# A change to a kernel

A Trainium2 kernel in raw Bass. Each change is traced through the code before it is run; then its result is given, and at the end why.

## The inputs

From the reference program:

~~~python
D_MODEL = 1024
BATCH = 1
SEQ = 256
DEPTH = 2
GRID_W = 64
CTX_LEN = 256
N_EVEN = (DEPTH + 1) // 2
N_ODD = DEPTH // 2
EPS = 1e-6
ROPE_HEAD_DIM = 64
ROPE_FREQS = ROPE_HEAD_DIM // 4
ROPE_BASE = 10000.0
SC_WIDTH = D_MODEL // 2
DA_HEADS = 4
DA_HEAD_DIM = ROPE_HEAD_DIM
DA_V_DIM = 2 * DA_HEAD_DIM
DA_QK_WIDTH = DA_HEADS * 2 * DA_HEAD_DIM
DA_WIDTH = DA_HEADS * DA_V_DIM
Q_BLOCK = 128
EVEN_SPLITS = (SC_WIDTH, 2 * SC_WIDTH, 3 * SC_WIDTH, 3 * SC_WIDTH + DA_QK_WIDTH, 3 * SC_WIDTH + 2 * DA_QK_WIDTH)
EVEN_IN = 3 * SC_WIDTH + 2 * DA_QK_WIDTH + DA_WIDTH
EVEN_OUT = SC_WIDTH + DA_WIDTH
POOL_WINDOWS = (2, 4, 8, 16)
POOL_RADII = tuple(w // 2 for w in POOL_WINDOWS)
POOL_GROUPS = 4
POOL_WIDTH = D_MODEL // 2
POOL_GROUP_DIM = POOL_WIDTH // POOL_GROUPS
RET_HEADS = 4
RET_QK_DIM = ROPE_HEAD_DIM
RET_V_DIM = 2 * RET_QK_DIM
RET_QK_WIDTH = RET_HEADS * RET_QK_DIM
RET_WIDTH = RET_HEADS * RET_V_DIM
RET_CHUNK = 128
ODD_OUT = POOL_WIDTH + RET_WIDTH
CHUNK = 64
def setup_inputs(seed=0):
    out = dict(first_inputs(seed))
    for name, value in second_inputs(seed + 1).items():
        if name != "x":
            out[name + "_2"] = value
    return out
def setup_inputs(seed=0):
    import zlib
    import numpy as np
    out = dict(_drawn_inputs(seed))
    spreads = {}
    factors = {'da_q_norm': 8.0,
     'da_k_norm': 8.0,
     'da_lq1': 8.0,
     'da_lk1': 8.0,
     'da_lq2': 8.0,
     'da_lk2': 8.0,
     'da_subln_g': 5.304,
     'pool_scale': 5.709,
     'ret_gn_g': 8.0,
     'ffn_conv_b': 8.0,
     'gdn_norm_w_2': 8.0,
     'hgrn_lb_logits_2': 8.0,
     'hgrn_norm_w_2': 8.0,
     'gla_w_gk2_2': 3.185,
     'gla_b_gk_2': 8.0,
     'gla_norm_w_2': 22.282}
    for name, (base, spread) in spreads.items():
        noise = np.random.default_rng([zlib.crc32(name.encode()), seed]).standard_normal(out[name].shape)
        drawn = base * np.exp(spread * noise) if base else spread * noise
        out[name] = __import__('jax').numpy.asarray(drawn.astype(out[name].dtype))
    for name, factor in factors.items():
        out[name] = (out[name] * factor).astype(out[name].dtype)
    return out
~~~

## The kernel

This version passes the check below. Parts that the changes do not touch are left out, as marked.

~~~python
import math
from contextlib import ExitStack, contextmanager
import numpy as np
import concourse.bass as bass
from concourse import mybir
from concourse.alu_op_type import AluOpType as ALU
F32 = mybir.dt.float32
F32R = mybir.dt.float32r
U32 = mybir.dt.uint32
ACT = mybir.ActivationFunctionType
AX_X = mybir.AxisListType.X
P = 128
D = 1024
KC = D // P
T = 256
TC = T // P
FF = 2816
FC = FF // P
EPS = 1e-6
LN_EPS = 1e-5
LAM_INIT = 0.8 - 0.6 * math.exp(-0.3 * 0)
DN_ALPHA = 8 ** 0.25
# ... lines 23 to 28 stand in the diff
NSUB = P // SUB
FIRST_LEVEL = 4
MOD_TILES = 16
MOD_LATER = 32 + 48
SHARED = 24
EV_OUT_MODS = 5
HR = 4
HG = 8
GDN_TILES = ([("k", h) for h in range(8)] + [("z", h) for h in range(6)] + [("q", h) for h in range(4)] + [("z", 6)]
# ... lines 38 to 62 left out
class Signal:
    def __init__(self, sem, ahead=0):
        self.sem, self.ahead, self.tally = sem, ahead, {}
# ... lines 66 to 70 left out
    def inc(self, by=1):
        self._of("sent")[1] += by
        return self.sem, by
    def sent(self):
        return self.sem, self._value("sent") + self.ahead
    def due(self, who, n=1):
        self._of(who)[1] += n
        return self.sem, self._value(who) + self.ahead
    def free(self, who, n=1):
        self._of(who)[1] += n
        return self.sem, self._value(who)
    def seen(self, who, back=0):
        return self.sem, self._value(who) + self.ahead - back
# ... lines 84 to 94 left out
def build(nc, a, out, stop=None):
    with ExitStack() as ctx:
# ... lines 97 to 101 left out
        def signal(name, ahead=0):
            s = Signal(ctx.enter_context(nc.semaphore(name)), ahead)
            signals.append(s)
            return s
        raw = sb("raw", [P, SLOTS, KC, P])
        w_hi = sb("w_hi", [P, SLOTS, KC, P], F32R)
        w_lo = sb("w_lo", [P, SLOTS, KC, P], F32R)
        with nc.sbuf_tensor("Xr", [P, KC, 2 * T], F32R) as Xr:
            pass
        X = sb("X", [P, KC, 2 * T])
        M = sb("M", [P, KC, T])
        R = sb("R", [P, 8, 512])
        W = sb("W", [P, 8, 512])
# ... lines 115 to 119 left out
        with nc.sbuf_tensor("mod_product", [P, D], F32) as mod_product:
# ... lines 121 to 134 left out
        with nc.sbuf_tensor("Pj", [P, 24, 2 * T], F32) as Pj:
            pass
        Fs = sb("Fs", [P, 24, 2 * T], F32R)
        with nc.sbuf_tensor("Hn", [P, 2 * KC, 2 * T], F32) as Hn:
            pass
        Xs = sb("Xs", [P, 2 * KC, 2 * T], F32R)
        hid = Fs[:, 0:22, :].rearrange("p c t -> p (c t)").rearrange("p (a c t) -> p a c t", a=2, t=T)
# ... lines 142 to 148 left out
        mod_places = [(Hn if j < 8 else Pj)[:, 2 * (j % 8):2 * (j % 8) + 2, :].rearrange("p c t -> p (c t)") for j in range(MOD_TILES)]
        x_scaled = [Pj[:, 16 + m, :] for m in range(KC)]
        c_rows = M[:, :, :].rearrange("p c t -> p (c t)").rearrange("p (s d) -> p s d", s=2)
        gb = psum("gb", [P, BANKS, 512])
        mb = psum("mb", [P, 3, 512])
        sbank = psum("sbank", [P, 512])
        free_banks = [mb[:, 2, :], sbank[:, :]]
        score_banks = [mb[:, 0, :], mb[:, 1, :], mb[:, 2, :], sbank[:, :]]
        vec_in = signal("vec_in")
        x_in = [signal(f"x_in{g}") for g in range(4)]
        mod_first = [signal(f"mod_first{g}") for g in range(MOD_TILES // 2)]
        mod_out = signal("mod_out")
        mod_kept = signal("mod_kept")
        const_made = signal("const_made")
        consts_rest = signal("consts_rest")
        later_consts = signal("later_consts")
        c_rows_in = signal("c_rows_in")
        c_rows_ready = signal("c_rows_ready")
# ... lines 167 to 172 stand in the diff
        loaded = [signal(f"loaded{s}") for s in range(SLOTS)]
        hi_ready = signal("hi_ready")
        lo_ready = signal("lo_ready")
        gemm_out = signal("gemm_out")
        gemm_taken = signal("gemm_taken", BANKS)
        dve_step = signal("dve_step")
        act_step = signal("act_step")
        stored = signal("stored")
# ... lines 181 to 261 left out
        gate_lo = signal("gate_lo")
        spans = signal("spans")
        spans_exp = signal("spans_exp")
        level_rows = signal("level_rows")
        low_ones = signal("low_ones")
        low_rank = signal("low_rank")
        low_kept = signal("low_kept")
        low_out = signal("low_out")
        block = ctx.enter_context(nc.Block())
# ... lines 271 to 277 stand in the diff
            plan = plan[:[p[0] for p in plan].index(stop) + 1]
        runs, kinds = [], []
        for name, n, kind in plan:
            if kind == "split":
                if not kinds or kinds[-1] == "raw":
                    runs.append(0)
                runs[-1] += n
            kinds += [kind] * n
        @block.sync
        def _(sp):
            def mod_pair(g):
                to = (Hn if g < 4 else Pj)[:, 4 * (g % 4):4 * (g % 4) + 4, :].rearrange("p c t -> p (c t)").rearrange("p (a n) -> p a n", a=2)
                sp.dma_start(to, a["mod"][2 * g:2 * g + 2].rearrange("a p n -> p a n")).then_inc(*mod_first[g].inc(16))
            sp.dma_start(vec[:, :], a["vec"]).then_inc(*vec_in.inc(16))
            mod_pair(0)
            mod_pair(1)
            for g in range(2, MOD_TILES // 2):
                mod_pair(g)
                if g < 6:
                    rows = slice(2 * (g - 2), 2 * (g - 1))
                    sp.dma_start(X[:, rows, :], a["x"][:, rows, :]).then_inc(*x_in[g - 2].inc(16))
            start = 0
            for name, first, n, kind in [(name, *run, kind) for name, n, kind in plan for run in ORDER.get(name, ((0, n),))]:
                down = name.startswith("down")
                src = a[name]
                def load(chunk, part, slot, after):
                    if after is not None:
                        sp.wait_ge(after[0].sem, after[1])
                    blocks = PARTS[part] if down else KC
                    of = src[chunk] if isinstance(chunk, int) else src[bass.ds(chunk, 1)].rearrange("a p n -> p (a n)")
                    sp.dma_start(raw[:, slot, 0:blocks, :].rearrange("p k n -> p (k n)"),
                                 of[:, part * KC * P:(part * KC + blocks) * P]).then_inc(loaded[slot].sem, 16)
                def used(g):
# ... lines 311 to 316 stand in the diff
                    start += n
                    continue
                per = 12 if down else SLOTS
                peel = 0 if start >= SLOTS and kinds[start - 1] == kinds[start] else per
                for t in range(peel):
                    load(t // 3 if down else first + t, t % 3 if down else 0, t % SLOTS, used(start + t - SLOTS))
                with sp.Fori(0, (n - peel) // per) as i:
                    for u in range(per):
                        g, t = start + peel + u - SLOTS, peel + u
                        by, count = used(g)
                        load(i * 4 + t // 3 if down else i * per + (first + t), t % 3 if down else 0, u % SLOTS, (by, i * per + count))
# ... lines 328 to 333 left out
        def pool_levels(pool):
# ... lines 335 to 337 left out
            same, upper, part = (X[:, r, T + P:2 * T] for r in range(3))
# ... lines 339 to 357 left out
        def _(pool):
# ... lines 359 to 366 left out
            for i, s in enumerate(s for s in signals if s.ahead):
                nc.gpsimd.memset(credit[:, i:i + 1], 0.0).then_inc(s.sem, s.ahead)
            def load(t, u):
                pool.dma_start(mod_ring[u], (a["mod_later"][t] if isinstance(t, int) else a["mod_later"][bass.ds(t, 1)].rearrange("a p n -> p (a n)"))).then_inc(mod_loaded[u].sem, 16)
# ... lines 371 to 415 left out
        class Ahead:
            def __init__(self, n):
                self.n, self.runs, self.left, self.at = n, list(runs), 0, 0
            def begin(self):
                self.left, self.at = self.runs.pop(0), 0
            def next(self):
                slot = (self.at + self.n) % SLOTS if self.left > self.n else None
                self.at += 1
                self.left -= 1
                return slot
# ... lines 426 to 428 left out
        ahead = {"act": Ahead(SLOTS), "dve": Ahead(AHEAD)}
        def split_hi(act, slot, fresh=False):
            if slot is None:
                return
            act.wait_ge(*loaded[slot].due("act", 16))
            if not fresh:
                act.wait_ge(*gemm_out.seen("act"))
            nc.scalar.activation(w_hi[:, slot], raw[:, slot], ACT.Identity).then_inc(*hi_ready.inc())
        def split_lo(dve, slot):
            if slot is None:
# ... lines 439 to 452 stand in the diff
        def act_tile(act, tiles=1, wait=False):
            for _ in range(tiles):
                here = gemm_out.due("act")
                if wait:
                    act.wait_ge(*here)
                split_hi(act, ahead["act"].next())
        def dve_tile(dve, tiles=1):
            for _ in range(tiles):
                split_lo(dve, ahead["dve"].next())
        def dve_pass(dve, tiles):
            with repeat(dve, tiles // SLOTS, *dve_counts):
                dve_tile(dve, SLOTS)
                gemm_out.due("dve", SLOTS)
                gemm_taken.due("dve", SLOTS)
            ahead["dve"].skip(tiles - SLOTS)
        def pe_block(to, w_slot, k, x_hi, x_lo, start, stop):
            nc.tensor.matmul(to, w_hi[:, w_slot, k, :], x_hi, start=start, stop=False)
            nc.tensor.matmul(to, w_hi[:, w_slot, k, :], x_lo, start=False, stop=False)
            return nc.tensor.matmul(to, w_lo[:, w_slot, k, :], x_hi, start=False, stop=stop)
        def pe_group(pe, first, n, ready, order=tuple(range(KC))):
            for u in range(first, first + AHEAD):
                pe.wait_ge(*lo_ready.due("pe"))
                pe.wait_ge(*gemm_taken.free("pe"))
            for k in order:
                ready(k)
                for u in range(first, first + AHEAD):
                    last = pe_block(gb[:, u % BANKS, 0:n], u % SLOTS, k, Xs[:, k, 0:n], Xs[:, KC + k, 0:n], k == order[0], k == order[-1])
                    if k == order[-1]:
                        last.then_inc(*gemm_out.inc())
        def pe_features(pe, tiles, n, ready=None):
            def tile(u):
                pe.wait_ge(*lo_ready.due("pe"))
                pe.wait_ge(*gemm_taken.free("pe"))
                for k in range(KC):
                    last = pe_block(gb[:, u % BANKS, 0:n], u % SLOTS, k, Xs[:, k, 0:n], Xs[:, KC + k, 0:n], k == 0, k == KC - 1)
                last.then_inc(*gemm_out.inc())
            peel = SLOTS if ready or tiles == SLOTS else 0
            if ready:
                pe_group(pe, 0, n, ready)
            for u in range(AHEAD if ready else 0, peel):
                tile(u)
            if tiles > peel:
                with repeat(pe, (tiles - peel) // SLOTS, (gemm_out, "sent", SLOTS), (gemm_taken, "pe", SLOTS), (lo_ready, "pe", SLOTS)):
                    for u in range(SLOTS):
                        tile(u)
        def pe_tokens(pe, tiles, n):
            with repeat(pe, tiles // SLOTS, (gemm_out, "sent", SLOTS), (gemm_taken, "pe", SLOTS), (lo_ready, "pe", SLOTS)):
                for u in range(0, SLOTS, 2):
                    pe.wait_ge(*lo_ready.due("pe", 2))
                    pe.wait_ge(*gemm_taken.free("pe", 2))
                    per = n // P // 2
                    for t in range(n // P):
                        to = gb[:, u + t // per, (t % per) * T:(t % per + 1) * T].rearrange("p (a c) -> p a c", a=2)
                        cols = slice(t * P, (t + 1) * P)
# ... lines 507 to 511 left out
                    last.then_inc(*gemm_out.inc(2))
# ... lines 513 to 517 left out
        def pe_stats(pe, n, layer_norm):
            pe.wait_ge(*sums_kept.due("pe"))
            if layer_norm:
                nc.tensor.matmul(mb[:, 2, 0:T], ones[:, :], x_sum, start=True, stop=False)
            nc.tensor.matmul(sbank[:, 0:n], ones[:, :], sq_sum(n), start=True, stop=False)
            if layer_norm:
                pe.wait_ge(*gemm_taken.seen("pe"))
                nc.tensor.matmul(mb[:, 2, 0:T], ones[:, :], X[:, KC - 1, 0:T], start=False, stop=True).then_inc(*mean_done.inc())
            pe.wait_ge(*sq_ready.due("pe", KC))
            nc.tensor.matmul(sbank[:, 0:n], ones[:, :], squares_at(KC - 1, n), start=False, stop=True).then_inc(*sum_done.inc())
        def pe_warm(pe, n):
            for _ in range(n):
                nc.tensor.matmul(mb[:, 0, :], ones[:, :], vec[:, 0:512], start=True, stop=True)
        def pe_out(pe, n, ready, layer_norm=False, warm=5, order=tuple(range(KC))):
            pe_group(pe, 0, n, ready, order)
            for m in range(AHEAD, KC):
                pe.wait_ge(*lo_ready.due("pe"))
                pe.wait_ge(*gemm_taken.free("pe"))
                for k in range(KC):
                    last = pe_block(gb[:, m % BANKS, 0:n], m % SLOTS, k, Xs[:, k, 0:n], Xs[:, KC + k, 0:n], k == 0, k == KC - 1)
# ... lines 538 to 566 stand in the diff
                nc.scalar.preload_act_table_set(name)
                table["now"] = name
        LN_EXP, SILU = "natural_log_exp_and_others", "silu_and_others"
        def act_squares(act, n, tiles):
            use_table(LN_EXP)
            for m in range(KC):
                act_tile(act, tiles) if tiles > 0 else gemm_out.due("act", -tiles)
                act.wait_ge(*gemm_taken.due("act"))
                if m > 2:
                    act.wait_ge(*sq_added.due("act"))
                nc.scalar.activation(squares_at(m, n) if m else sq_sum(n), X[:, m, 0:n], ACT.Square, scale=1 / 32).then_inc(*sq_ready.inc())
            sq_added.due("act")
        def normed_tile(m, n):
            return W[:, 4 + m % 4, :] if n > T else work[:, m, :]
        def act_rms(act, layer, norm, n):
            act.wait_ge(*sum_done.due("act_sum"))
            alink(act, nc.scalar.activation(W[:, 2, 0:n], sbank[:, 0:n], ACT.Ln, bias=eps[:, 0:1]))
# ... lines 584 to 593 left out
        def dve_split(dve, src, k, n, sig):
            link(dve, nc.vector.tensor_copy(Xs[:, k, 0:n], src))
            nc.vector.tensor_tensor(Xs[:, KC + k, 0:n], src, Xs[:, k, 0:n], ALU.subtract).then_inc(*sig.inc())
        def dve_rms(dve, n):
            sum_done.due("dve_sum")
            dve.wait_ge(*rstd_ready.due("dve"))
            def norm(m):
                if m >= 4 and n > T:
                    dve.wait_ge(*h_ready.sent())
                nc.vector.tensor_tensor(normed_tile(m, n)[:, 0:n], X[:, m, 0:n], W[:, 3, 0:n], ALU.mult).then_inc(*normed.inc())
            norm(0)
            norm(1)
            for m in range(KC):
# ... lines 607 to 609 left out
                if n == T:
                    nc.vector.tensor_tensor(Xs[:, KC + m, 0:T], work[:, m, :], Xs[:, m, 0:T], ALU.subtract).then_inc(*h_ready.inc())
                else:
                    dve_split(dve, normed_tile(m, n)[:, 0:n], m, n, h_ready)
        def pe_h(pe):
            def ready(k):
                pe.wait_ge(*h_ready.due("pe"))
            return ready
# ... lines 618 to 623 left out
        def dve_ln(dve, split=True):
# ... lines 625 to 627 left out
            def centre(m):
                nc.vector.tensor_tensor(work[:, m, :], X[:, m, 0:T], W[:, 2, T:2 * T], ALU.subtract).then_inc(*centred.inc())
# ... lines 630 to 636 left out
            nc.vector.tensor_tensor(W[:, 3, 0:T], sbank[:, 0:T], W[:, 2, 0:T], ALU.subtract).then_inc(*moments.inc())
# ... lines 638 to 640 left out
            for m in range(KC):
# ... lines 642 to 646 left out
                if split:
                    nc.vector.tensor_tensor(Xs[:, KC + m, 0:T], X[:, m, 0:T], Xs[:, m, 0:T], ALU.subtract).then_inc(*h_ready.inc())
        def act_ln(act, which, i, split=True):
# ... lines 650 to 652 left out
            for m in range(KC):
                act.wait_ge(*normed.due("act"))
                gain = dict(bias=vcol(f"{which}_b", KC * i + m), scale=vcol(f"{which}_g", KC * i + m))
                if split:
                    nc.scalar.activation(Xs[:, m, 0:T], work[:, m, :], ACT.Identity, **gain)
                nc.scalar.activation(X[:, m, 0:T], work[:, m, :], ACT.Identity, **gain).then_inc(*affine.inc())
        def dve_sums(dve, m, n, layer_norm):
# ... lines 660 to 662 left out
            dve.wait_ge(*gemm_taken.seen("dve"))
            if layer_norm:
                if m > 1:
                    dve.wait_ge(*x_added.sent())
                nc.vector.tensor_tensor(x_sum, X[:, 0, 0:T] if m == 1 else x_sum, X[:, m, 0:T], ALU.add).then_inc(*x_added.inc())
            if m > 1:
                dve.wait_ge(*sq_added.sent())
            dve.wait_ge(*sq_ready.seen("dve"))
            nc.vector.tensor_tensor(sq_sum(n), sq_sum(n), squares_at(m, n), ALU.add).then_inc(*sq_added.inc())
            if m == KC - 2:
                dve.wait_ge(*sq_added.sent())
# ... lines 674 to 680 stand in the diff
                if tiles > 0:
                    dve_tile(dve, max(tiles - 1, 1))
                dve.wait_ge(*gemm_out.due("dve", abs(tiles)))
                gemm_taken.due("dve")
                if layer is None:
# ... lines 686 to 694 stand in the diff
                            last.then_inc(*dve_step.inc())
                last.then_inc(*gemm_taken.inc())
                if stats:
                    dve_sums(dve, m, stats, layer is None)
                if tiles > 1:
                    dve_tile(dve)
        def dve_ffn(dve, layer, n, split=True, mods=None):
            conv = layer is not None
            def pair(i):
                for u in range(2):
                    j = i * 2 + u
                    ab, bb = gb[:, 2 * u, 0:n], gb[:, 2 * u + 1, 0:n]
                    dve_tile(dve)
                    here = gemm_out.due("dve")
                    if conv:
                        dve.wait_ge(*here)
                        at = lambda c: vec[:, bass.ds(i * 2 + (u + c), 1)] if not isinstance(i, int) else vec[:, j + c:j + c + 1]
                        tap = [at(VC["ffn_conv"] + 66 * layer + 22 * t) for t in range(3)]
# ... lines 713 to 722 left out
                    dve.wait_ge(*gemm_out.due("dve"))
# ... lines 724 to 727 left out
                    if split:
                        link(dve, nc.vector.tensor_tensor(g, g, bb, ALU.mult))
                        link(dve, nc.vector.tensor_copy(hid[:, 0, jj, :], g))
                        nc.vector.tensor_tensor(hid[:, 1, jj, :], g, hid[:, 0, jj, :], ALU.subtract).then_inc(*gemm_taken.inc(2))
                    else:
                        nc.vector.tensor_tensor(Pj[:, jj, 0:n], g, bb, ALU.mult).then_inc(*gemm_taken.inc(2))
# ... lines 734 to 744 left out
        def act_ffn(act, layer, n, split=True):
            conv = layer is not None
            use_table(SILU)
            def pair():
                for u in range(2):
                    act_tile(act, 1, wait=not conv)
                    if conv:
                        act.wait_ge(*conv_done.due("act"))
                    src = W[:, 6 + u, 0:n] if conv else gb[:, 2 * u, 0:n]
                    nc.scalar.activation(W[:, 4 + u, 0:n], src, ACT.Silu).then_inc(*silu_done.inc())
# ... lines 755 to 762 left out
        def act_keep(act, chunks, to, src, func=ACT.Identity):
            if func == ACT.Silu:
                use_table(SILU)
            with repeat(act, chunks // BANKS, *act_counts, (gemm_taken, "sent", BANKS)) as i:
                for u in range(BANKS):
                    act_tile(act, 1, wait=True)
                    gemm_taken.due("act")
                    nc.scalar.activation(to(i * BANKS + u), src(gb[:, u, :]), func).then_inc(*gemm_taken.inc())
            ahead["act"].skip(chunks - BANKS)
        def act_keep_tokens(act, tiles, n, to):
            per = n // P // 2
            with repeat(act, tiles // BANKS, *act_counts, (gemm_taken, "sent", BANKS)) as i:
                for u in range(0, BANKS, 2):
                    act_tile(act, 2, wait=True)
                    gemm_taken.due("act", 2)
                    for b in range(2):
                        nc.scalar.activation(to(i * 2 + u // 2)[:, b * per:(b + 1) * per, :],
                                             gb[:, u + b, 0:per * T].rearrange("p (t n) -> p t n", n=T), ACT.Identity).then_inc(*gemm_taken.inc())
# ... lines 781 to 786 left out
        def gn_sums(pe, count, parts=1, banks=score_banks, start=True):
# ... lines 788 to 797 left out
        def gn_roots(act, items, out=0, parts=1, banks=score_banks, floor=eps[:, 0:1]):
# ... lines 799 to 803 left out
            def hi(i):
                src, _, gate = items[i]
                y = src if gate is None else gate
                act.wait_ge(*gn_y.due("act"))
                nc.scalar.activation(gn_rows(i, y, out), y, ACT.Identity).then_inc(*gn_hi.inc())
# ... lines 809 to 815 left out
        def gn_dve_out(dve, items, parts=1, out=0):
            n = 2 * T // parts
            def gated(i):
                dve.wait_ge(*gn_sq.due("dve"))
                src, gains, gate = items[i]
                if gate is None:
                    nc.vector.tensor_scalar(src, src, gains[0], None, ALU.mult).then_inc(*dve_step.inc())
# ... lines 823 to 827 left out
            def apply(i):
                src, gains, gate = items[i]
# ... lines 830 to 838 left out
            def lo(i):
                src, _, gate = items[i]
                y = src if gate is None else gate
                dve.wait_ge(*gn_hi.due("dve"))
                nc.vector.tensor_tensor(gn_rows(i, y, KC + out), y, gn_rows(i, y, out), ALU.subtract).then_inc(*gn_applied.inc())
# ... lines 844 to 852 left out
        def rope_pe(pe, src, i, wait):
            wait()
            pe.wait_ge(*roped.free("pe"))
            nc.tensor.matmul(free_banks[i % 2][:, 0:T], swap[:, :], src[:, 0:T], start=True, stop=True).then_inc(*turned.inc())
        def rope_dve(dve, src, i):
            dve.wait_ge(*turned.due("dve"))
            dve.wait_ge(*roped.sent())
            nc.vector.tensor_tensor(W[:, 2, 0:T], src[:, 0:T], rope_cos[:, :], ALU.mult).then_inc(*dve_step.inc())
            link(dve, nc.vector.tensor_tensor(W[:, 2, T:2 * T], free_banks[i % 2][:, 0:T], rope_sin[:, :], ALU.mult))
            nc.vector.tensor_tensor(src[:, 0:T], W[:, 2, 0:T], W[:, 2, T:2 * T], ALU.add).then_inc(*roped.inc())
# ... lines 863 to 865 left out
        def pe_first(pe):
            pe.wait_ge(*silu_c_ready.due("pe"))
            for j in range(MOD_TILES):
                if j % 2 == 0:
                    pe.wait_ge(*mod_first[j // 2].due("pe", 16))
                if j == 14:
                    sq_ready.due("pe", KC)
                    pe.wait_ge(*sq_added.due("pe", KC - 1))
                    nc.tensor.matmul(sbank[:, :], ones[:, :], sq_sum(2 * T), start=True, stop=True).then_inc(*sum_done.inc())
# ... lines 875 to 886 left out
        def act_first(act):
# ... lines 888 to 891 left out
            def keep(b):
                act.wait_ge(*mod_out.due("act"))
                nc.scalar.activation(mod_row[:, b * 512:(b + 1) * 512], gb[0:2, b, :], ACT.Identity).then_inc(*mod_kept.inc())
            def square(m):
# ... lines 896 to 899 left out
                nc.scalar.activation(first_squares(m), X[:, m, :], ACT.Square, scale=1 / 32).then_inc(*sq_ready.inc())
# ... lines 901 to 926 left out
        def dve_first(dve):
# ... lines 928 to 935 left out
            def scaled(m):
                nc.vector.tensor_tensor(x_scaled[m], X[:, m, :], W[:, 3, :], ALU.mult).then_inc(*normed.inc())
# ... lines 938 to 962 left out
        def dve_mod_tile(dve, at, u):
            dve.wait_ge(*mod_loaded[u].due("dve", 16))
            here = slice(at, at + 1) if isinstance(at, int) else bass.ds(at, 1)
            sums = small[:, 80 + 2 * u:82 + 2 * u]
            product = W[:, 2:4, :].rearrange("p c t -> p (c t)")
            for s in range(2):
                last = nc.vector.tensor_tensor_reduce(mod_ring[u] if s else product, mod_ring[u], c_rows[:, s, :], 1.0, 0.0, ALU.mult, ALU.add,
                                                      sums[:, s:s + 1])
                link(dve, last)
            b = vcol("mod_b", 0, 96)
            nc.vector.tensor_tensor(mod_all[:, here, :], sums.unsqueeze(1), b[:, here].unsqueeze(2).broadcast_to([P, 1, 2]),
                                    ALU.add).then_inc(*mod_used.inc())
# ... lines 975 to 1011 left out
        def pe_even(pe):
            pe.wait_ge(*lam_prod.due("pe"))
            nc.tensor.matmul(mb[:, 2, 0:2], ones[0:64, :], small[0:64, 0:2], start=True, stop=True).then_inc(*lam_sum.inc())
            def norm(s):
                if s < 8:
                    pe.wait_ge(*gn_sq.due("pe"))
                    nc.tensor.matmul(mb[:, s % 2, :], halves[:, :], W[:, 4 + s % 2, :], start=True, stop=True).then_inc(*gn_sum.inc())
                if 2 <= s < 10:
                    rope_pe(pe, Pj[:, s - 2], s - 2, lambda: pe.wait_ge(*gn_applied.due("pe")))
# ... lines 1021 to 1025 left out
            for n in range(4, 8):
                pe.wait_ge(*lo_ready.due("pe"))
                pe.wait_ge(*gemm_taken.free("pe"))
                half(gb[:, n % BANKS, :], n % SLOTS, range(KC)).then_inc(*gemm_out.inc())
                norm(n - 4)
            for u in (0, 2):
                pe.wait_ge(*lo_ready.due("pe", 2))
                pe.wait_ge(*gemm_taken.free("pe", 2))
                for t in range(4):
                    to = gb[:, u + t // 2, (t % 2) * T:(t % 2 + 1) * T].rearrange("p (a c) -> p a c", a=2)
                    cols = slice(t * P, (t + 1) * P)
# ... lines 1037 to 1041 left out
                    if t == 3:
                        last.then_inc(*gemm_out.inc(2))
# ... lines 1044 to 1059 left out
            def mix(u):
                h, b = UNITS[u]
                if b == 0 and h:
                    pe.wait_ge(*gn_sq.seen("pe", -h))
# ... lines 1064 to 1069 left out
            def unit(s):
# ... lines 1071 to 1074 left out
                if s == 0:
                    pe.wait_ge(*roped.seen("pe"))
                    pe.wait_ge(*gemm_taken.seen("pe", 1))
                if s < len(UNITS):
                    score(s)
                if s == 20:
                    for h in range(HR):
                        pe.wait_ge(*gn_sq.due("pe"))
                        nc.tensor.matmul(score_banks[h], ones[:, :], Pj[:, 4 + h, :], start=True, stop=True).then_inc(*gn_sum.inc())
            for n in range(12, 24):
                pe.wait_ge(*lo_ready.due("pe"))
                gemm_taken.free("pe")
                pe.wait_ge(*gemm_taken.seen("pe", 3 if n == 12 else 2))
                half(gb[:, n % 2, :], n % SLOTS, range(0, 4))
                unit(2 * (n - 12))
                half(gb[:, n % 2, :], n % SLOTS, range(4, KC)).then_inc(*gemm_out.inc())
                unit(2 * (n - 12) + 1)
            pe.wait_ge(*gemm_taken.seen("pe"))
            pe_out(pe, 2 * T, lambda k: pe.wait_ge(*mix_ready.due("pe")), warm=7, order=(4, 5, 6, 7, 0, 1, 2, 3))
        def act_even(act):
            act.wait_ge(*lam_sum.due("act"))
            nc.scalar.activation(small[:, 2:4], mb[:, 2, 0:2], ACT.Exp).then_inc(*lam_exp.inc())
# ... lines 1097 to 1100 left out
            def keep(n, bank):
                gemm_taken.due("act")
                act.wait_ge(*gemm_out.due("act"))
                nc.scalar.activation(Pj[:, n, :], gb[:, bank, :], ACT.Identity).then_inc(*gemm_taken.inc())
                split_hi(act, ahead["act"].next())
            def keep_tokens(u):
                gemm_taken.due("act", 2)
                act.wait_ge(*gemm_out.due("act", 2))
                for b in range(2):
                    nc.scalar.activation(Pj[:, 8 + 2 * b:10 + 2 * b, u * P:(u + 2) * P], gb[:, u + b, :].rearrange("p (t n) -> p t n", n=T),
                                         ACT.Identity).then_inc(*gemm_taken.inc())
                for _ in range(2):
                    split_hi(act, ahead["act"].next())
            def square(i):
                nc.scalar.activation(W[:, 4 + i % 2, :], Pj[:, i, :], ACT.Square, scale=1 / 8).then_inc(*gn_sq.inc())
# ... lines 1116 to 1151 left out
            def keep_turned(u):
                n = 2 * T if UNITS[u][1] < 2 else T
                act.wait_ge(*probs_turned.due("act"))
                nc.scalar.activation(turned_of(u)[:, 0:n], mb[:, 2, 0:n], ACT.Identity).then_inc(*probs_kept.inc())
# ... lines 1156 to 1183 left out
        def dve_even(dve):
# ... lines 1185 to 1277 left out
            def lo(i):
                dve.wait_ge(*mix_hi.due("dve"))
                k = (i + HR) % KC
                nc.vector.tensor_tensor(Xs[:, KC + k, :], mix_rows[i], Xs[:, k, :], ALU.subtract).then_inc(*mix_ready.inc())
# ... lines 1282 to 1456 left out
        def pe_gdn(pe, i, ready):
# ... lines 1458 to 1664 left out
            for g in range(4):
                if g % 2 == 0:
                    pe.wait_ge(*act_a.due("pe"))
                bank = gb[:, (2 + g) % 4, :]
# ... lines 1669 to 1677 left out
        def head_items(mixer):
            gain = {"gdn0": vcol("gdn_norm", 0), "gdn1": vcol("gdn_norm", 1), "hgrn": vcol("hgrn_norm")}[mixer]
            first = 2 if mixer in ("gdn0", "gdn1") else 0
            bank = lambda g: gb[:, (first + g) % 4, :].rearrange("p (h t) -> p h t", h=2)
            return [(bank(g), [gain], P2[:, 24 + 2 * g:26 + 2 * g, :]) for g in range(HG // 2)]
        def act_gdn(act, i):
# ... lines 1684 to 1808 left out
            for c, to, bank in ((0, v_new[0], gb), (1, state, mb), (2, v_new[1], gb)):
                for g in range(2):
                    act.wait_ge(*pe_a.due("act"))
                    nc.scalar.activation(to[:, 4 * g:4 * g + 4, :], bank[:, g, :].rearrange("p (h t) -> p h t", h=4), ACT.Identity).then_inc(*act_a.inc())
# ... lines 1813 to 1818 left out
        def dve_gdn(dve, i):
# ... lines 1820 to 1968 left out
            for l in range(FIRST_LEVEL, LEVELS):
                for g in range(4):
                    if l > FIRST_LEVEL:
                        dve.wait_ge(inv_done.sem, inv_base_dve[0] + 4 * (l - 1 - FIRST_LEVEL) + g + 1)
# ... lines 1973 to 1978 left out
                    nc.vector.copy_predicated(pair(inv_T), mask[0], mb[:, g % 2, :].rearrange("p (j t) -> p j t", j=4)).then_inc(*inv_done.inc())
# ... lines 1980 to 2027 left out
        def pe_gla_core(pe, z):
# ... lines 2029 to 2039 left out
            def own_scores(g):
                for h in range(4 * g, 4 * g + 4):
                    for t in range(TC):
                        b = 2 * (h % 4) + t
                        cols = slice(t * P, (t + 1) * P)
# ... lines 2045 to 2047 left out
            def level_scores(u):
                for l in levels_of(z.units[u][1]):
                    pe.wait_ge(*level_rows.due("pe"))
                    bank, keys, queries = score_bank(u, l), key_of(u, l), query_of(u, l)
# ... lines 2052 to 2060 left out
            pe.wait_ge(*gemm_taken.seen("pe"))
            pe.wait_ge(*gate_lo.due("pe"))
            pe.wait_ge(*level_ready.seen("pe") if z.name == "gla" else level_ready.due("pe"))
# ... lines 2064 to 2067 left out
            for u in range(len(z.units)):
                if u < 2:
                    pe.wait_ge(*mixed.due("pe") if u < z.heads // 4 else mixed.seen("pe"))
# ... lines 2071 to 2087 left out
            pe_out(pe, T, lambda k: None if k % 2 else pe.wait_ge(*gn_applied.due("pe")), layer_norm=True)
# ... lines 2089 to 2163 left out
        def act_hgrn(act):
# ... lines 2165 to 2167 left out
            for c in range(KC):
                act_tile(act, 1, wait=True)
                gemm_taken.due("act")
                nc.scalar.activation(z.k[:, c, :], gb[:, c % BANKS, 0:T], ACT.Exp, scale=-1.0).then_inc(*gemm_taken.inc())
# ... lines 2172 to 2178 left out
            for b in range(4):
                nc.scalar.activation(Xs[:, 2 * b:2 * b + 2, T:2 * T], score_banks[b].rearrange("p (a c) -> p a c", a=2), ACT.Identity).then_inc(*gate_hi.inc())
            act_keep_tokens(act, 4, T, lambda i: z.v[:, :, bass.ds((i + 2) * T, T)])
            act_gla_core(act, z)
        def dve_hgrn(dve):
# ... lines 2184 to 2201 left out
            dve.wait_ge(*gemm_taken.seen("dve"))
# ... lines 2203 to 2244 left out
        def act_gla(act):
# ... lines 2246 to 2249 left out
            nc.scalar.activation(gk_T[0:16, :], sbank[0:16, 0:T], ACT.Identity).then_inc(*low_kept.inc())
# ... lines 2251 to 2257 left out
            nc.scalar.activation(Xs[:, 0:4, T:2 * T], M[:, 0:4, :], ACT.Identity).then_inc(*gate_hi.inc())
            act_keep_tokens(act, 4, T, lambda i: z.v[:, :, bass.ds((i + 2) * T, T)])
            act_gla_core(act, z)
        def dve_gla(dve):
# ... lines 2262 to 2269 left out
            nc.vector.scalar_tensor_tensor(out=gate_log32, in0=gate_y, scalar=0.0, in1=gate_log32, op0=ALU.min, op1=ALU.subtract).then_inc(*gate_turned.inc())
            dve.wait_ge(*gate_turned.sent())
            dve.wait_ge(*gate_hi.due("dve"))
            nc.vector.tensor_tensor(Xs[:, KC:KC + 4, T:2 * T], M[:, 0:4, :], Xs[:, 0:4, T:2 * T], ALU.subtract).then_inc(*gate_lo.inc())
            dve_pass(dve, 4)
            dve_gla_core(dve, z)
        names = [p[0] for p in plan]
        second = [(i, m) for i, m in enumerate(("gdn0", "hgrn", "gla", "gdn1"))]
        @block.tensor
        def _(pe):
            pe.wait_ge(*const_made.due("pe", 4))
            pe_first(pe)
# ... lines 2282 to 2297 stand in the diff
            if "ev_in" in names:
                act_even(act)
                act_squares(act, 2 * T, 1)
                act.wait_ge(*mod_ready.due("act"))
# ... lines 2302 to 2311 stand in the diff
                act_odd(act)
                act_squares(act, T, 1)
                act_rms(act, 1, 1, T)
            if "up1" in names:
                act_ffn(act, 1, T)
                for m in range(KC):
                    act_tile(act, 3)
                    gemm_taken.due("act")
            for i, mixer in second:
                if f"{mixer}_in" in names:
                    {"hgrn": act_hgrn, "gla": act_gla}.get(mixer, lambda e: act_gdn(e, i // 3))(act)
                    act_squares(act, T, 1)
                    act_ln(act, "mix", i)
                if f"up_2_{i}" in names:
                    act_ffn(act, None, T)
                    act_squares(act, T, 3)
# ... lines 2328 to 2333 left out
        def _(dve):
# ... lines 2335 to 2337 left out
                                    ALU.mult).then_inc(*lam_prod.inc())
            dve_picks(dve)
            dve_first(dve)
            if "ev_in" in names:
                dve_even(dve)
                dve.wait_ge(*mod_summed.due("dve", 2))
                dve_residual(dve, 0, 2, 2 * T, 1, lambda m: dve_mods(dve, 1 if 1 <= m <= EV_OUT_MODS else 0), stats=2 * T)
                dve.wait_ge(*mod_summed.due("dve", SHARED // 4 - 2))
                dve_mod_done(dve, 0, (1,))
# ... lines 2347 to 2358 stand in the diff
                dve_residual(dve, 1, 2, T, 1, stats=T)
                dve_rms(dve, T)
            if "up1" in names:
                dve_ffn(dve, 1, T)
                dve_residual(dve, 1, 5, T, 3)
                dve.wait_ge(*gemm_taken.seen("dve"))
                for m in range(KC):
                    dve_split(dve, X[:, m, 0:T], m, T, h_ready)
            for i, mixer in second:
                if f"{mixer}_in" in names:
                    {"hgrn": dve_hgrn, "gla": dve_gla}.get(mixer, lambda e: dve_gdn(e, i // 3))(dve)
                    dve_residual(dve, None, 0, T, 1, stats=T)
                    dve_ln(dve)
                if f"up_2_{i}" in names:
                    dve_ffn(dve, None, T)
                    dve_residual(dve, None, 0, T, 3, stats=T)
                    dve_ln(dve, split=i < 3)
def shape_tables():
# ... lines 2377 to 2406 left out
    for g, r in enumerate((1, 2, 4, 8)):
        lo, hi = np.clip(q - r, 0, T), np.clip(q + r + 1, 0, T)
# ... lines 2409 to 2430 left out
    r["od_in"] = tile(np.concatenate([w[:, 512:1536], w[:, 0:512], w[:, 1536:2048]], 1))
# ... lines 2432 to 2479 left out
~~~

## The check

Each version is built for the chip and then run in the instruction-level simulator with its race detector on. The run must end, and the outputs must be finite and agree with the reference within bounds. A version can fail by a data race, a semaphore race, a deadlock, NaN or inf, wrong values, a read of memory that it has not written, or a refusal by the build. The simulator fills memory that was never written with NaN and refuses most reads of bytes that still belong to an earlier tile.

## Change 1, to the kernel above

~~~diff
--- before.py
+++ after.py
@@ -23,6 +23,8 @@
 SLOTS = 4
 AHEAD = SLOTS - 1
 PARTS = (8, 8, 6)
+WIDE = 16
+HI_RING = 10
 BANKS = 4
 LEVELS = 7
 SUB = 16
@@ -167,6 +169,8 @@
         mod_loaded = [signal(f"mod_loaded{s}") for s in range(4)]
         mod_used = signal("mod_used")
         mod_weighted = signal("mod_weighted")
+        hidden_ready = signal("hidden_ready")
+        hidden_hi_ready = signal("hidden_hi_ready")
         mod_summed = signal("mod_summed")
         mix_hi = signal("mix_hi")
         conv_made = signal("conv_made")
@@ -271,7 +275,7 @@
         def vcol(name, i=0, n=1):
             return vec[:, VC[name] + i:VC[name] + i + n]
         plan = [("ev_in", 24, "split"), ("ev_out", 8, "split"), ("up0", 44, "split"),
-                ("down0", 24, "raw"), ("od_in", 16, "split"), ("od_out", 8, "split"), ("up1", 44, "split"), ("down1", 24, "split")]
+                ("down0", WIDE + KC, "split"), ("od_in", 16, "split"), ("od_out", 8, "split"), ("up1", 44, "split"), ("down1", 24, "split")]
         for i, (mixer, n) in enumerate((("gdn0", 32), ("hgrn", 32), ("gla", 24), ("gdn1", 32))):
             plan += [(f"{mixer}_in", n, "split"), (f"{mixer}_out", 8, "split"), (f"up_2_{i}", 44, "split"), (f"down_2_{i}", 24, "split")]
         if stop:
@@ -311,6 +315,18 @@
                     if g < 0:
                         return None
                     return (gemm_out, g + 1) if kinds[g] == "raw" else (lo_ready, kinds[:g + 1].count("split"))
+                if name == "down0":
+                    for t in range(n):
+                        by, count = used(start + t - SLOTS)
+                        sp.wait_ge(by.sem, count)
+                        if t < WIDE:
+                            to, of = raw[:, t % SLOTS], src[:, :, t * P:(t + 1) * P].rearrange("m p n -> p m n")
+                        else:
+                            to = raw[:, t % SLOTS, 0:FC - WIDE, :].rearrange("p k n -> p (k n)")
+                            of = src[t - WIDE, :, WIDE * P:FC * P]
+                        sp.dma_start(to, of).then_inc(loaded[t % SLOTS].sem, 16)
+                    start += n
+                    continue
                 if name in ("ev_in", "gdn0_in", "gdn1_in"):
                     for t in range(n):
                         load(even_chunk(t) if name == "ev_in" else gdn_chunk(t), 0, t % SLOTS, used(start + t - SLOTS))
@@ -439,14 +455,6 @@
                 return
             dve.wait_ge(*hi_ready.due("dve"))
             nc.vector.tensor_tensor(w_lo[:, slot], raw[:, slot], w_hi[:, slot], ALU.subtract).then_inc(*lo_ready.inc())
-        def act_begin(act):
-            ahead["act"].begin()
-            for slot in range(SLOTS):
-                split_hi(act, slot)
-        def dve_begin(dve):
-            ahead["dve"].begin()
-            for slot in range(AHEAD):
-                split_lo(dve, slot)
         act_counts = ((hi_ready, "sent", BANKS), *((loaded[s], "act", 16) for s in range(SLOTS)), (gemm_out, "act", BANKS),
                       (gemm_taken, "act", BANKS))
         dve_counts = ((lo_ready, "sent", BANKS), (hi_ready, "dve", BANKS), (gemm_out, "dve", BANKS), (gemm_taken, "dve", BANKS))
@@ -538,29 +546,67 @@
                 last.then_inc(*gemm_out.inc())
             pe_stats(pe, n, layer_norm)
             pe_warm(pe, warm)
-        def pe_ffn(pe, n, split, stats, layer_norm=False, warm=5):
+        def pe_ffn(pe, n, stats, layer_norm=False, warm=5):
             pe_features(pe, 2 * FC, n, pe_h(pe))
-            if not split:
-                for s in range(SLOTS):
-                    loaded[s].due("pe", 16 * runs[0] // SLOTS)
             for m in range(KC):
                 pe.wait_ge(*gemm_taken.free("pe"))
                 for part, blocks in enumerate(PARTS):
                     slot = (3 * m + part) % SLOTS
-                    pe.wait_ge(*(lo_ready.due("pe") if split else loaded[slot].due("pe", 16)))
+                    pe.wait_ge(*lo_ready.due("pe"))
                     for b in range(blocks):
                         k = KC * part + b
                         if m == 0:
                             pe.wait_ge(*gemm_taken.seen("pe", 2 * FC + 1 - 2 * (k + 1)))
-                        to = gb[:, m % BANKS, 0:n]
-                        if split:
-                            last = pe_block(to, slot, b, hid[:, 0, k, :], hid[:, 1, k, :], k == 0, k == FC - 1)
-                        else:
-                            last = nc.tensor.matmul(to, raw[:, slot, b, :], Pj[:, k, 0:n], start=k == 0, stop=k == FC - 1)
+                        last = pe_block(gb[:, m % BANKS, 0:n], slot, b, hid[:, 0, k, :], hid[:, 1, k, :], k == 0, k == FC - 1)
                     last.then_inc(*gemm_out.inc())
             if stats:
                 pe_stats(pe, stats, layer_norm)
                 pe_warm(pe, warm)
+        down_banks = [mb[:, 0, :], mb[:, 1, :], mb[:, 2, :], sbank[:, :]] + [gb[:, u, :] for u in range(BANKS)]
+        def hidden_hi(k):
+            return Xs[:, k % HI_RING if k < WIDE else HI_RING + k - WIDE, :]
+        def pe_ffn0(pe):
+            pe_features(pe, 2 * FC, 2 * T, pe_h(pe))
+            for k in range(WIDE):
+                pe.wait_ge(*lo_ready.due("pe"))
+                pe.wait_ge(*hidden_ready.due("pe"))
+                for m in range(KC):
+                    if k == 0 and m in (4, 6):
+                        pe.wait_ge(*gemm_taken.seen("pe", 6 - m))
+                    last = pe_block(down_banks[m], k % SLOTS, m, hidden_hi(k), Fs[:, k, :], k == 0, False)
+                last.then_inc(*gemm_out.inc())
+            pe.wait_ge(*hidden_ready.due("pe", FC - WIDE))
+            for m in range(KC):
+                pe.wait_ge(*lo_ready.due("pe"))
+                for k in range(WIDE, FC):
+                    last = pe_block(down_banks[m], m % SLOTS, k - WIDE, hidden_hi(k), Fs[:, k, :], False, k == FC - 1)
+                last.then_inc(*gemm_out.inc())
+            gemm_taken.free("pe", KC)
+            pe_stats(pe, 2 * T, False)
+            pe_warm(pe, 8)
+        def act_down0(act):
+            def hi(k):
+                act.wait_ge(*gemm_taken.seen("act", 0 if k == FC - 1 else 2))
+                nc.scalar.activation(hidden_hi(k), Pj[:, k, :], ACT.Identity).then_inc(*hidden_hi_ready.inc())
+            act.wait_ge(*gemm_out.seen("act"))
+            for k in range(3):
+                hi(k)
+            for k in range(WIDE):
+                act_tile(act, 1, wait=True)
+                for j in (k + 3,) if k + 3 < WIDE else (2 * k - 10, 2 * k - 9):
+                    hi(j)
+        def dve_down0(dve):
+            def lo(k):
+                dve.wait_ge(*hidden_hi_ready.due("dve"))
+                nc.vector.tensor_tensor(Fs[:, k, :], Pj[:, k, :], hidden_hi(k), ALU.subtract).then_inc(*hidden_ready.inc())
+            for k in range(3):
+                lo(k)
+            for k in range(WIDE):
+                dve_tile(dve)
+                for j in (k + 3,) if k + 3 < WIDE else (2 * k - 10, 2 * k - 9):
+                    lo(j)
+                dve_mod_tile(dve, MOD_LATER + MOD_TILES - WIDE + k, k % 4)
+            gemm_out.due("dve", WIDE)
         table = {"now": None}
         def use_table(name):
             if table["now"] != name:
@@ -674,7 +720,7 @@
                 if layer_norm:
                     dve.wait_ge(*x_added.sent())
                 nc.vector.memset(small[:, 156:157], 0.0).then_inc(*sums_kept.inc())
-        def dve_residual(dve, layer, part, n, tiles, beside=None, stats=0):
+        def dve_residual(dve, layer, part, n, tiles, beside=None, stats=0, banks=None):
             for m in range(KC):
                 if beside:
                     beside(m)
@@ -686,9 +732,10 @@
                     last = nc.vector.scalar_tensor_tensor(out=X[:, m, 0:T], in0=X[:, m, 0:T], scalar=DN_ALPHA,
                                                           in1=gb[:, m % BANKS, 0:T], op0=ALU.mult, op1=ALU.add)
                 else:
+                    bank = banks[m] if banks else gb[:, m % BANKS, :]
                     for s in range(n // T):
                         cols = slice(s * T, (s + 1) * T)
-                        last = nc.vector.scalar_tensor_tensor(out=X[:, m, cols], in0=gb[:, m % BANKS, cols],
+                        last = nc.vector.scalar_tensor_tensor(out=X[:, m, cols], in0=bank[:, cols],
                                                               scalar=modv[:, layer, part * KC + m, s:s + 1],
                                                               in1=X[:, m, cols], op0=ALU.mult, op1=ALU.add)
                         if s + 1 < n // T:
@@ -2282,16 +2329,16 @@
             if "ev_in" in names:
                 pe_even(pe)
             if "up0" in names:
-                pe_ffn(pe, 2 * T, False, 2 * T, warm=12)
+                pe_ffn0(pe)
             if "od_in" in names:
                 pe_odd(pe)
             if "up1" in names:
-                pe_ffn(pe, T, True, 0)
+                pe_ffn(pe, T, 0)
             for i, mixer in second:
                 if f"{mixer}_in" in names:
                     {"hgrn": pe_hgrn, "gla": pe_gla}.get(mixer, lambda e, r: pe_gdn(e, i // 3, r))(pe, pe_h(pe))
                 if f"up_2_{i}" in names:
-                    pe_ffn(pe, T, True, T, layer_norm=True, warm=5 if i < 3 else 0)
+                    pe_ffn(pe, T, T, layer_norm=True, warm=5 if i < 3 else 0)
         @block.scalar
         def _(act):
             act_first(act)
@@ -2302,10 +2349,8 @@
                 act_rms(act, 0, 1, 2 * T)
             if "up0" in names:
                 act_ffn(act, 0, 2 * T, split=False)
-                for s in range(SLOTS):
-                    loaded[s].due("act", 16 * 24 // SLOTS)
-                act_squares(act, 2 * T, -3)
-                act_begin(act)
+                act_down0(act)
+                act_squares(act, 2 * T, 1)
                 act.wait_ge(*mod_ready.due("act"))
                 act_rms(act, 1, 0, 2 * T)
             if "od_in" in names:
@@ -2347,12 +2392,9 @@
                 dve_rms(dve, 2 * T)
             if "up0" in names:
                 dve_ffn(dve, 0, 2 * T, split=False, mods=SHARED)
-                def beside(m):
-                    for t in range(64 + 2 * m, 66 + 2 * m):
-                        dve_mod_tile(dve, MOD_TILES + t, t % 4)
-                dve_residual(dve, 0, 5, 2 * T, -3, beside, stats=2 * T)
+                dve_down0(dve)
+                dve_residual(dve, 0, 5, 2 * T, 1, stats=2 * T, banks=down_banks)
                 dve_mod_done(dve, 1, (0, 1))
-                dve_begin(dve)
                 dve_rms(dve, 2 * T)
             if "od_in" in names:
                 dve_odd(dve)
~~~

### Trace

1. Hunks in order.
- Constants `WIDE = 16`, `HI_RING = 10`.
- Two signals, `hidden_ready` and `hidden_hi_ready`.
- Plan: `down0` becomes 24 "split" tiles, so `runs` is one run.
- SP: a special load loop for `down0`, touching `raw` and `loaded`.
- `act_begin` and `dve_begin` removed.
- `pe_ffn` loses its raw path. `pe_ffn0`, `act_down0` and `dve_down0` use `Xs`, `Fs`/`Pj`, `mb`, `sbank`, `gb`.
- `dve_residual` gains `banks`.
- The call sites: PE `pe_ffn0`; ACT `act_down0` and `act_squares(act, 2 * T, 1)`; DVE `dve_down0` and a residual with `tiles=1`.

2. Load shapes. The old `load` takes `src[chunk]` as [128, 2816] for 8 chunks, so `src` is [8, 128, 2816]. For t = 0, `src[:, :, 0:128]` rearranged to "p m n" is [128, 8, 128], the shape of `raw[:, 0]`. At t = 15 the columns are 1920:2048. At t = 16..23 the source is [128, 768] and the target is 6·128 = 768. Block (k, m) holds the same bytes that the old path put in its block k of chunk m. Partitions are dim 0 on the SBUF side.

3. Slot reuse by SP. `down0` starts at 24+8+44 = 76. At t = 0, g = 72 and the wait is `lo_ready` ≥ 73. At t = 23, g = 95 and the wait is ≥ 96. `split_lo` of a tile follows its `split_hi` through `hi_ready`, so both readers of `raw` are done. `od_in` starts at 100, a multiple of 4. Its `peel` is now 0, and its loop takes counts from the same `lo_ready`.

4. Do the split pipelines survive without the two begin functions? With one run, `next()` gives a slot at the tail of up0 as it already did for up1 into a split down1. ACT runs 4 ahead. Its trips are 16 in `act_down0` and 8 in `act_squares`, 24 in all. It ends with od_in tiles 0 to 3 split, which is what `act_begin` did. DVE has 16 + 8 trips, 3 ahead, ending with od_in 0 to 2. Whether an unprinted line still calls a begin function cannot be seen; the `fresh` argument suggests that the first stage has its own start. The tail of the up0 loops is also unprinted, but the same function serves up1, after which the run continues.

5. Is `hidden_hi` safe in `Xs`? Rows are k % 10 for k < 16, and 10..15 for k = 16..21, within 16. `Xs` holds the up0 operand until `act.wait_ge(*gemm_out.seen("act"))`, which covers all 44 up0 tiles: the ACT tally must be complete there, since the passing code counted the following tiles on top of it. Ring reuse: j = 10 is issued at trip k = 7 after `act_tile(act, 1, wait=True)` saw PE tile 7 finish. Row 0 was read by PE tile 0 and by `lo(0)`, and PE tile 0 waited for `hidden_ready`. At j = 15, trip 12, row 5 was finished by tile 5. Rows 10..15 are written once.

6. Are the hidden values there when ACT reads them? `gemm_taken.seen("act", 2)` covers 42 takes of up0, and each j gives `inc(2)` after `Pj[:, jj, 0:n]`; j ≤ 20 is therefore complete. k = 21 uses back 0. The j sequence is 0,1,2, then 3..15 for k = 0..12, then (16,17), (18,19), (20,21). All 22 appear in order.

7. In place: `lo` writes `Fs[:, k]`, whose storage `Pj` shares, from `Pj[:, k]` minus `hidden_hi(k)`. It waits for `hidden_hi_ready`, so ACT has read `Pj[:, k]`. DVE's own earlier write is ordered through `gemm_taken` and ACT. Input and output have equal addresses per element, and this is a two-source operation, which the Trainium skill's VectorE page caps below the 2-port modes, so no half-split reordering arises. Both matmul operands are written as F32R.

8. PSUM. `down_banks` are mb0, mb1, mb2, sbank, gb0..gb3: eight distinct banks. Each gets `start` only at k = 0 and stop at k = 21. The skill's PSUM page says a first matmul clears the bits of its own 2 KiB bank, so eight open groups in eight banks do not disturb each other. At m = 4, `seen("pe", 2)` gives 42 takes, so gb0 and gb1 (tiles 40, 41) are free. At m = 6 all 44 are taken, so gb2 and gb3 are free. The last reader of sbank before up0 is `act_rms`, whose result feeds the h that PE waits for. The mb readers of the even stage precede ev_out.

9. Counts. `hidden_ready` on PE: 16 single waits, then 6, giving 22 against 22 increments. `lo_ready`: 16 + 8. `gemm_out`: 24 on PE; ACT 16 + 8; DVE `gemm_out.due("dve", WIDE)` plus 8. `gemm_taken`: PE `free("pe", KC)` without a wait, ACT 8, DVE increments 8. With 4 credits, od tile 0 is the ninth claim and waits for five takes, so m = 4, which is gb0, is taken. Tile 1 needs m = 5, gb1. The bank order agrees.

10. Deadlock? PE tile 0 needs `lo(0)`, needing `hi(0)`, needing only up0. At middle trip k = 8: ACT waits for PE tile 8, splits tile 12 (SP needed `lo_ready` of tile 8, given at DVE trip 5), then `hi(11)`. DVE trip 8 splits tile 11, whose hi came at ACT trip 7, then `lo(11)`. PE tile 9 needs `lo(9)` from DVE trip 6. At trip 15 ACT waits for PE tile 15 and gives `hi(20)` and `hi(21)`; DVE follows and PE resumes. In the residual, m = 1 splits tile 20, whose hi ACT makes before its square of m = 0. No cycle.

11. sbank is both down bank 3 and the target of `pe_stats`. Can the sum overwrite bank 3 early? `pe_stats` begins with `sums_kept.due("pe")`, incremented at m = 6 after `sq_added`. Residual 3 raised `gemm_taken`, ACT's square 3 waited for it, and `sq_added` follows that square. The read is ordered first. `pe_warm` on mb0 comes later still. While DVE reads bank m, the down0 matmuls that PE has left write only bank m + 1 or beyond.

12. Do the squares and modulation collide with the longer life of `Xs`? `squares_at` is unprinted, but ev_out squares ran while PE still read `Xs`, and the old down0 squares ran while PE still read `Pj`, both with n = 512. Neither buffer can be their place at rows now live. Modulation tiles: 80+16-16+k = 80..95 with ring k % 4, the old indices `16 + 64..79` with the same ring slots. The product sits in `W[:, 2:4]`, free after `dve_rms`. The ring already coexisted with up0's full `Xs` and `Pj` rows 0..21.

13. After down0, `dve_rms` rewrites `Xs` only after `rstd_ready`, which follows PE's sum, issued behind all down0 matmuls. MATMULs complete in program order on TensorE by the skill. `dve_residual` keeps one PSUM tensor input, legal for VectorE. Two more semaphores are a small addition; the total cannot be formed.

14. Forecast: every new producer has a matching wait and the counts balance. The riskiest access is sbank serving as down bank 3 and then as the statistics bank, closed by `pe.wait_ge(*sums_kept.due("pe"))`. The remaining doubt lies in unprinted lines, namely a surviving call to a removed function and the up0 loop tails. The version should pass.

Verdict before the run: it passes the check (chance of passing: 86 in 100).

### Result

The version passed the check. It also gave the right result on a Trainium2 chip.

## Why change 1 passed

A near version failed with a data race:

~~~text
RaceCondition: Single-core race (core 0)
READ(Xs) without proper synchronization with prior op WRITE(Xs) which is Activation instruction #335, but this READ is only synchronized with Activation instructions through #333.
Prior Instruction I-14724 : ACT Activation wait:S[gemm_taken]>=78 out=[dt.float32r@Xs_set+2048:[[8192, 128], [1, 512]]] in=[dt.float32@Pj_set+7168:[[12288, 128], [1, 512]], 0, 1, 0] func=ActivationFunctionType.Identity  update:S[hidden_hi_ready]++1
[cut]
~~~

From that version to this one:

~~~diff
--- before.py
+++ after.py
@@ -594,8 +594,6 @@
             for k in range(WIDE):
                 act_tile(act, 1, wait=True)
-                if k + 3 < WIDE:
-                    hi(k + 3)
-                if WIDE - FC + WIDE <= k:
-                    hi(FC - WIDE + k)
+                for j in (k + 3,) if k + 3 < WIDE else (2 * k - 10, 2 * k - 9):
+                    hi(j)
         def dve_down0(dve):
             def lo(k):
@@ -606,8 +604,6 @@
             for k in range(WIDE):
                 dve_tile(dve)
-                if k + 3 < WIDE:
-                    lo(k + 3)
-                if WIDE - FC + WIDE <= k:
-                    lo(FC - WIDE + k)
+                for j in (k + 3,) if k + 3 < WIDE else (2 * k - 10, 2 * k - 9):
+                    lo(j)
                 dve_mod_tile(dve, MOD_LATER + MOD_TILES - WIDE + k, k % 4)
             gemm_out.due("dve", WIDE)
~~~

`pe_ffn0` waits one `hidden_ready` per wide tile: `pe.wait_ge(*hidden_ready.due("pe"))`. The wait at tile k asks for k + 1 increments and says nothing about which row raised them. It is sound only if `lo` runs in the order 0, 1, 2, ... 15. The new line `for j in (k + 3,) if k + 3 < WIDE else (2 * k - 10, 2 * k - 9):` keeps that order in both engines: trips 0 to 12 give rows 3 to 15, and trips 13 to 15 give 16 to 21. The last six are covered by `hidden_ready.due("pe", FC - WIDE)`.

The near version mixed the two families. From k = 10 it ran 13, 16, 14, 17, 15, 18. The fifteenth increment was then `lo(16)`, while PE tile 14 reads row 14.

The message fits. The write takes `Pj_set+7168`, which is 14 · 512, and fills `Xs_set+2048`, which is row 4 = 14 % `HI_RING`. It is ACT #335, and the reader was ordered only through #333, likely `hi(16)` with a weight split between. The reader is likely the tile 14 matmul; the message does not name it. The counting rule comes from the code, the mixed row order from the diff, and the unordered write of row 14 from the message.

The trace in hindsight. The recounts hold: 73 and 96 for SP, 42 takes for j ≤ 20, the fifth take for od tile 0.

Step 6 came nearest, by writing out the `hi` order up to 21, and step 9 matched 16 + 6 waits with 22 increments. Neither said that the k-th wait must be met by row k, which the balanced count alone does not give: the near version also balanced at 22 and raced. So the real risk was closed only in part. The forecast named sbank's reuse as the riskiest access, and it was not the one that had failed.

Steps 4, 8 and 12 leaned on left-out lines for the loop tails, the earlier `mb` readers, `squares_at` and the modulation ring. The pass settles those doubts for this version.

To carry over. When a consumer counts increments of one semaphore to know that a particular row is ready, write out the producer's order of rows beside the consumer's, not just the totals, especially where two index ranges are produced in the same loop trips.
